# A change to a kernel

A Trainium2 kernel in raw Bass. Each change is traced through the code before it is run; then its result is given, and at the end why.

## The inputs

From the reference program:

~~~python
D_MODEL = 2048
BATCH = 1
SEQ = 256
DEPTH = 2
SB_HEADS = 4
SB_HEAD_DIM = 128
SB_WIDTH = SB_HEADS * SB_HEAD_DIM
Q_BLOCK = 128
SSD_HEADS = 24
SSD_HEAD_DIM = 64
SSD_WIDTH = SSD_HEADS * SSD_HEAD_DIM
SSD_GROUPS = 4
SSD_STATE = 128
SSD_CONV = 4
SSD_CHUNK = 128
SSD_CONV_CH = SSD_WIDTH + 2 * SSD_GROUPS * SSD_STATE
AB_IN = 3 * SB_WIDTH + SSD_WIDTH + SSD_CONV_CH + SSD_HEADS
AB_SPLITS = [SB_WIDTH, 2 * SB_WIDTH, 3 * SB_WIDTH, 3 * SB_WIDTH + SSD_WIDTH, 3 * SB_WIDTH + SSD_WIDTH + SSD_CONV_CH]
AB_OUT = SB_WIDTH + SSD_WIDTH
LRU_WIDTH = 1536
LRU_BLOCK = 128
LRU_BLOCKS = LRU_WIDTH // LRU_BLOCK
LRU_CONV = 4
LRU_C = 8.0
S5_GROUPS = 32
S5_GROUP_CH = 16
S5_WIDTH = S5_GROUPS * S5_GROUP_CH
S5_STATE = 64
S5_CHUNK = 128
CD_IN = 2 * LRU_WIDTH + S5_WIDTH
CD_OUT = LRU_WIDTH + S5_WIDTH
D_FF = 4096
FFN_CONV = 3
EPS = 1e-6
N_EVEN = (DEPTH + 1) // 2
N_ODD = DEPTH // 2
kernel_name = 'hybrid_sb_ssd_rglru_s5_trunk'
~~~

The reference program's inputs, by name, type and shape:

~~~text
x: float32 [1, 256, 2048]
norm_mix: float32 [2, 2048]
norm_ffn: float32 [2, 2048]
norm_final: float32 [2048]
ab_w_in: float32 [1, 2048, 5656]
ab_conv_w: float32 [1, 4, 2560]
ab_conv_b: float32 [1, 2560]
ab_dt_bias: float32 [1, 24]
ab_a_log: float32 [1, 24]
ab_d_skip: float32 [1, 24]
ab_ssd_norm: float32 [1, 1536]
ab_w_out: float32 [1, 2048, 2048]
cd_w_in: float32 [1, 2048, 3584]
cd_conv_w: float32 [1, 4, 1536]
cd_conv_b: float32 [1, 1536]
cd_w_a: float32 [1, 12, 128, 128]
cd_b_a: float32 [1, 1536]
cd_w_i: float32 [1, 12, 128, 128]
cd_b_i: float32 [1, 1536]
cd_lambda: float32 [1, 1536]
cd_log_dt: float32 [1, 32]
cd_a_re: float32 [1, 32, 64]
cd_a_im: float32 [1, 32, 64]
cd_b_re: float32 [1, 32, 64, 16]
cd_b_im: float32 [1, 32, 64, 16]
cd_c_re: float32 [1, 32, 16, 64]
cd_c_im: float32 [1, 32, 16, 64]
cd_d_skip: float32 [1, 512]
cd_w_glu: float32 [1, 512, 512]
cd_b_glu: float32 [1, 512]
cd_w_out: float32 [1, 2048, 2048]
ffn_w_up: float32 [2, 2048, 8192]
ffn_conv_w: float32 [2, 3, 4096]
ffn_conv_b: float32 [2, 4096]
ffn_w_down: float32 [2, 4096, 2048]
~~~

## The kernel

This version passes the check below. Parts that the changes do not touch are left out, as marked.

~~~python
from contextlib import ExitStack
import concourse.bass as bass
from concourse import mybir
ALU = mybir.AluOpType
ACT = mybir.ActivationFunctionType
F32 = mybir.dt.float32
F32R = mybir.dt.float32r
P = 128
TOK = 256
TT = TOK // P
D = 2048
KT = D // P
COLS = 512
FT = COLS // P
HK = 2
RING = 4
EPS = 1e-6
SB_HEADS, SB_DH = 4, 128
SSD_HEADS, SSD_P, SSD_GROUPS, SSD_N, SSD_CONV = 24, 64, 4, 128, 4
SSD_W = SSD_HEADS * SSD_P
XT = SSD_W // P
RH = SSD_HEADS // SSD_GROUPS
LRU_W, LRU_CONV, LRU_C = 1536, 4, 8.0
LT = LRU_W // P
# ... lines 25 to 28 left out
DFF, FFN_CONV = 4096, 3
HT = DFF // P
# ... lines 31 to 43 left out
NPARAM = _at
# ... lines 45 to 67 left out
PER_GROUP = KT // HK
DT_UNITS = 2
CHUNKS = D // COLS
AB_UNITS = sum(DT_UNITS if k == "dt" else PER_GROUP for k, _ in AB_GROUPS)
CD_UNITS = PER_GROUP * len(CD_GROUPS)
CD_STEPS = GATE_AT[-1] + 7
OUT_UNITS = CHUNKS * PER_GROUP
UP_ITERS = DFF // COLS
UP_UNITS = UP_ITERS * 2 * PER_GROUP
DOWN_PER = HT // HK
DOWN_UNITS = CHUNKS * DOWN_PER
U_AB = 0
U_OUT0 = U_AB + AB_UNITS
U_UP0 = U_OUT0 + OUT_UNITS
U_DOWN0 = U_UP0 + UP_UNITS
U_CD = U_DOWN0 + DOWN_UNITS
U_OUT1 = U_CD + CD_UNITS
U_UP1 = U_OUT1 + OUT_UNITS
U_DOWN1 = U_UP1 + UP_UNITS
U_END = U_DOWN1 + DOWN_UNITS
AB_ACCS = sum({"dt": 1, "v": TT}.get(k, FT) for k, _ in AB_GROUPS)
CD_ACCS = FT * len(CD_GROUPS)
OUT_ACCS = CHUNKS * TT
UP_ACCS = UP_ITERS * 2 * FT
A_AB = 0
A_OUT0 = A_AB + AB_ACCS
A_UP0 = A_OUT0 + OUT_ACCS
A_DOWN0 = A_UP0 + UP_ACCS
A_CD = A_DOWN0 + OUT_ACCS
A_OUT1 = A_CD + CD_ACCS
A_UP1 = A_OUT1 + OUT_ACCS
A_DOWN1 = A_UP1 + UP_ACCS
A_END = A_DOWN1 + OUT_ACCS
# ... lines 101 to 103 left out
D_DOWN0 = D_OUT0 + CHUNKS
D_CD = D_DOWN0 + CHUNKS
D_OUT1 = D_CD + (FT - 1) * len(CD_GROUPS)
D_DOWN1 = D_OUT1 + CHUNKS
A_NORM = [0, A_UP0, A_CD, A_UP1, A_END]
H_AB = 0
H_UP0 = H_AB + AB_ACCS - TT
H_CD = H_UP0 + 2 * UP_ITERS
H_UP1 = H_CD + CD_ACCS
GELU_C = 0.7978845608028654
GELU_K = 0.044715
TWO_PI = (6.28125, 0.0019350051879882812, 3.01991598196e-07)
ROUND = 12582912.0
def trunk(nc, t, out):
    def at(name, shape, dtype, offset):
        return nc.alloc_sbuf_tensor_at(name, shape, dtype, offset=offset)
    KB = 1024
    base = 16512
    raw = at("raw", [P, RING, HK * COLS], F32, base)
    w_hi = at("w_hi", [P, RING, HK * COLS], F32R, base + 16 * KB)
    w_lo = at("w_lo", [P, RING, HK * COLS], F32R, base + 32 * KB)
    res = at("res", [P, TT, D], F32, base + 48 * KB)
    y = at("y", [P, KT, 2, TOK], F32R, base + 64 * KB)
    hff = at("hff", [P, HT, 2, TOK], F32R, base + 96 * KB)
    cat = hff
    mix2 = base + 128 * KB
    xn = at("xn", [P, TT, D], F32, mix2)
    c0 = base + 160 * KB
    params = at("params", [P, NPARAM], F32, c0)
    ident = at("ident", [P, P], F32, c0 + 2304)
    ones = at("ones", [P, P], F32, c0 + 2304 + 512)
# ... lines 135 to 141 stand in the diff
    c8 = at("c8", [P, LT], F32, c1 + 384)
    parity = at("parity", [P, 2], F32, c1 + 448)[:, :]
    strips = at("strips", [P, 8], F32, c1 + 480)[:, :]
# ... lines 145 to 149 left out
    tmp = at("tmp", [P, FT, TOK], F32, mix1 + 32 * KB)
# ... lines 151 to 183 left out
    g_fin = at("g_fin", [P, D], F32, mix1)
    with ExitStack() as ctx:
        ps = ctx.enter_context(nc.psum_tensor("ps", [P, 8, COLS], F32))
        def sem(name):
            return ctx.enter_context(nc.semaphore(name))
        raw_loaded = [sem(f"raw_loaded{n}") for n in range(RING)]
        hi_ready, lo_ready, unit_used = sem("hi_ready"), sem("lo_ready"), sem("unit_used")
        acc_done, acc_free, half_copied = sem("acc_done"), sem("acc_free"), sem("half_copied")
        x_loaded, rows_loaded, small_loaded = sem("x_loaded"), sem("rows_loaded"), sem("small_loaded")
# ... lines 193 to 199 stand in the diff
        xtap0, xconv, xact, z_act = sem("xtap0"), sem("xconv"), sem("xact"), sem("z_act")
        dt_abs, dt_exp, dt_w, dt_ln, dt_a, cs_ready = (
            sem("dt_abs"), sem("dt_exp"), sem("dt_w"), sem("dt_ln"), sem("dt_a"), sem("cs_ready"))
        cs_turned, cs_t_ready, x_turned, xdt_ready = (
            sem("cs_turned"), sem("cs_t_ready"), sem("x_turned"), sem("xdt_ready"))
        cb_done, cb_free, cs_spread, decay_ready, decay_cut, m_ready, yh_done, ys_ready = (
            sem("cb_done"), sem("cb_free"), sem("cs_spread"), sem("decay_ready"), sem("decay_cut"),
            sem("m_ready"), sem("yh_done"), sem("ys_ready"))
        sq_ready, sq_summed, gn_ms, gn_sd, gn_rstd = (
            sem("sq_ready"), sem("sq_summed"), sem("gn_ms"), sem("gn_sd"), sem("gn_rstd"))
        o_ready, o_hi, o_lo = sem("o_ready"), sem("o_hi"), sem("o_lo")
        zs_done, ln_ready, sp_ready, sp_cut, zs_full, w_exp, w_cut, att_done = (
            sem("zs_done"), sem("ln_ready"), sem("sp_ready"), sem("sp_cut"),
# ... lines 213 to 227 left out
        gfin_loaded, out_ready, stored = sem("gfin_loaded"), sem("out_ready"), sem("stored")
# ... lines 229 to 238 left out
        def plus(n, it, per):
            return n if it is None else it * per + n
        def flat(b):
            return b[:, :, :].rearrange("p a b -> p (a b)")
        def pcol(name, n):
            return params[:, COL[name] + n:COL[name] + n + 1]
        block = ctx.enter_context(nc.Block())
        @block.sync
        def _(sp):
# ... lines 248 to 267 left out
            def out_proj(u, w, per):
                with sp.Fori(0, CHUNKS) as i:
                    for k in range(per):
                        load(u + k, w[:, HK * k:HK * k + HK, bass.ds(i * COLS, COLS)], i, per)
            def up_proj(u, w):
                with sp.Fori(0, UP_ITERS) as i:
                    for part in range(2):
                        for k in range(PER_GROUP):
                            load(u + part * PER_GROUP + k,
                                 w[:, HK * k:HK * k + HK, bass.ds(i * COLS + (1 - part) * DFF, COLS)],
                                 i, 2 * PER_GROUP)
            x_rows = t["x"][0].rearrange("(tt p) d -> p tt d", p=P)
            for tt in range(TT):
                sp.dma_start(res[:, tt, :], x_rows[:, tt, :]).then_inc(x_loaded, 16)
# ... lines 282 to 285 left out
            in_proj(U_CD, w_cd, CD_GROUPS)
            out_proj(U_OUT1, w_out[1], PER_GROUP)
            up_proj(U_UP1, w_up[1])
            out_proj(U_DOWN1, w_down[1], DOWN_PER)
        @block.tensor
        def _(pe):
            def unit(u, it=None, per=0):
# ... lines 293 to 303 stand in the diff
                        pe.matmul(ps[:, bank0 + f, :], half(w_hi, u)[:, kk, cols],
                                  y[:, kt, :, :].rearrange("p a b -> p (a b)"),
                                  start=kt == 0, stop=False)
                        mm = pe.matmul(ps[:, bank0 + f, 0:TOK], half(w_lo, u)[:, kk, cols], y[:, kt, 0, :],
                                       start=False, stop=kt == KT - 1)
                mm.then_inc(unit_used, 1)
            def tm_unit(u, k, per_acc, lhs, banks, it=None, per=0):
                unit(u, it, per)
                for tt in range(TT):
                    for kk in range(HK):
                        kt = HK * k + kk
                        hi = lhs[:, kt, 0, tt * P:tt * P + P]
                        lo = lhs[:, kt, 1, tt * P:tt * P + P]
                        pe.matmul(banks(tt), hi, half(w_hi, u)[:, kk, :], start=kt == 0, stop=False)
                        pe.matmul(banks(tt), hi, half(w_lo, u)[:, kk, :], start=False, stop=False)
                        mm = pe.matmul(banks(tt), lo, half(w_hi, u)[:, kk, :], start=False,
                                       stop=kt == HK * per_acc - 1)
                    if k == per_acc - 1 and tt < TT - 1:
                        mm.then_inc(acc_done, 1)
                mm.then_inc(unit_used, 1)
            def dt_units(u, a):
                for k in range(DT_UNITS):
                    unit(u + k)
                    if k == 0:
                        pe.wait_ge(acc_free, a - FT + 1)
                    for kk in range(KT // 2):
                        kt = k * KT // 2 + kk
                        w = [parts[:, (u + k) % RING, kk * P:kk * P + P] for parts in (w_hi, w_lo)]
                        pe.matmul(ps[:, a % FT, :], w[0], y[:, kt, :, :].rearrange("p a b -> p (a b)"),
# ... lines 333 to 363 stand in the diff
                for n in range(PT):
                    rows = min(P, NPARAM - n * P)
                    mm = pe.transpose(ps[:, n // 4, (n % 4) * P:(n % 4) * P + rows], prow[0:rows, n, :],
                                      ident[0:rows, 0:rows])
                mm.then_inc(rows_turned, 1)
                pe.wait_ge(params_ready, 1)
            def turn_dt():
                pe.wait_ge(cs_ready, 1)
                for tt in range(TT):
                    pe.transpose(ps[:, 4, tt * 32:tt * 32 + SSD_HEADS], dts[:, tt * P:tt * P + P],
                                 ident[0:SSD_HEADS, 0:SSD_HEADS])
                    mm = pe.transpose(ps[:, 4, 64 + tt * 32:64 + tt * 32 + SSD_HEADS], cs[:, tt * P:tt * P + P],
                                      ident[0:SSD_HEADS, 0:SSD_HEADS])
                mm.then_inc(cs_turned, 1)
            def turn_x(n):
                if n == 0:
                    pe.wait_ge(xact, 5)
                tt, q = n % TT, n // TT
                if n >= 2:
                    pe.wait_ge(xdt_ready, n - 1)
                for j in range(4):
                    mm = pe.transpose(ps[:, 5 + n % 2, j * P:j * P + P],
                                      xbc[:, 4 * q + j, tt * P:tt * P + P], ident[:, :])
                mm.then_inc(x_turned, 1)
            def ssd_spread(n):
# ... lines 389 to 401 left out
                for j in range(2):
                    h = 2 * n + j
                    mm = pe.matmul(ps[:, 5, j * TOK:j * TOK + TOK],
# ... lines 405 to 466 left out
            def mix_ab():
                u, a, m = U_AB, A_AB, 0
                for kind, _ in AB_GROUPS:
                    if kind == "dt":
                        dt_units(u, a)
                        u, a, m = u + DT_UNITS, a + 1, m + DT_UNITS
                        continue
                    if kind == "v":
                        pe.wait_ge(acc_free, a - 2)
                    for k in range(PER_GROUP):
# ... lines 477 to 491 stand in the diff
                        kt = HK * k + kk
                        cols = slice(f * P, f * P + P)
                        pe.matmul(ps[:, bank[f], :], half(w_hi, u)[:, kk, cols],
                                  y[:, kt, :, :].rearrange("p a b -> p (a b)"), start=kt == 0, stop=False)
                        mm = pe.matmul(ps[:, bank[f], 0:TOK], half(w_lo, u)[:, kk, cols], y[:, kt, 0, :],
                                       start=False, stop=kt == KT - 1)
                    if k == PER_GROUP - 1 and f < FT - 1:
                        mm.then_inc(acc_done, 1)
# ... lines 500 to 505 stand in the diff
                                          b_pad[:, ri, 4 * q:4 * q + 4, :, :].rearrange("p a b c -> p (a b c)"),
                                          ident[:, :])
                for ri in range(2):
                    for q in range(UT):
                        mm = pe.transpose(ps[:, 6 + ri, q * P:q * P + P],
                                          c_pad[:, ri, q, :, :].rearrange("p a b -> p (a b)"), ident[:, :])
                mm.then_inc(s5_turned, 1)
# ... lines 513 to 523 left out
            def s5_in(j):
                q, jj = j // 4, j % 4
                rows = slice(32 * jj, 32 * jj + 32)
# ... lines 527 to 531 left out
                for ri in range(2):
                    mm = pe.matmul(ps[:, 6, ri * TOK:ri * TOK + TOK], bb[rows, ri, q, :], ut[rows, q, :],
                                   start=ri == 0, stop=True, skip_group_check=True)
                mm.then_inc(bu_done, 1)
            def s5_out(j):
                q, jj = j // 4, j % 4
                rows = slice(32 * jj, 32 * jj + 32)
# ... lines 539 to 541 left out
                for ri in range(2):
                    mm = pe.matmul(ps[rows, 7, 0:TOK], cc[:, ri, q, rows], st[:, j % 2, ri, :],
                                   start=ri == 0, stop=ri == 1)
                mm.then_inc(y5_done, 1)
            def glu():
                pe.wait_ge(glu_in, 1)
                pe.wait_ge(glu_loaded, 16)
                for f in range(UT):
                    for k in range(UT):
                        mm = pe.matmul(ps[:, 4 + f, 0:TOK], w_glu[:, k, f * P:f * P + P], ut[:, k, :],
# ... lines 552 to 558 stand in the diff
                        s5_out(j)
                    if m == at_:
                        s5_in(j)
                for g, at_ in enumerate(LRU_AT):
                    if m == at_ + 5:
                        gates(g, (0, 1))
# ... lines 565 to 576 stand in the diff
                kt = HK * k + HK
                if kt <= SB_HEADS:
# ... lines 579 to 584 stand in the diff
                    pe.wait_ge(o_lo, XT + kt)
                else:
                    pe.wait_ge(g5_lo, kt - LT)
# ... lines 588 to 605 stand in the diff
            def link(ins):
                chain[0] += 1
                ins.then_inc(a_chain, 1)
                act.wait_ge(a_chain, chain[0])
            def split(u, it=None, per=0):
                if u >= U_END and it is None:
                    return
                act.wait_ge(raw_loaded[u % RING], plus(16 * (u // RING + 1), it, 16 * per // RING))
# ... lines 614 to 627 stand in the diff
                    for k in range(PER_GROUP - 1):
                        split(u + k + RING, i, 2 * PER_GROUP)
                    act.wait_ge(unit_used, i * 2 * PER_GROUP + (u + PER_GROUP))
                    act.activation(tmp[:, :, :], ps[:, 0:FT, TOK:2 * TOK], ACT.Copy).then_inc(half_copied, 1)
                    split(u + PER_GROUP - 1 + RING, i, 2 * PER_GROUP)
                    act.wait_ge(ffn_conv, i + (done + 1))
                    act.activation(cv[:, :, :], cv[:, :, :], ACT.Silu).then_inc(ffn_act, 1)
                    for k in range(PER_GROUP, 2 * PER_GROUP - 1):
                        split(u + k + RING, i, 2 * PER_GROUP)
                    act.wait_ge(unit_used, i * 2 * PER_GROUP + (u + 2 * PER_GROUP))
                    act.activation(ffn_tv[:, :, :], ps[:, FT:2 * FT, TOK:2 * TOK], ACT.Copy).then_inc(half_copied, 1)
                    split(u + 2 * PER_GROUP - 1 + RING, i, 2 * PER_GROUP)
                    act.wait_ge(ffn_h, i + (done + 1))
                    act.activation(hff[:, bass.ds(i * FT, FT), 0, :], ffn_v[:, :, :], ACT.Copy).then_inc(ffn_hi, 1)
# ... lines 642 to 663 stand in the diff
                    dims = " ".join("abc"[:len(src.shape)])
                    flat = src.rearrange(f"{dims} -> ({dims})").rearrange("(r p) -> r p", p=P)
                    act.dma_start(prow[p:p + m, tile, :], flat[r:r + m, :]).then_inc(rows_loaded, 16)
                act.dma_start(tiny[0:SSD_HEADS, 16:17], t["ab_dt_bias"].rearrange("a h -> h a")).then_inc(small_loaded, 16)
                act.dma_start(tiny[0:SSD_HEADS, 17:18], t["ab_a_log"].rearrange("a h -> h a")).then_inc(small_loaded, 16)
# ... lines 669 to 693 left out
            def ab_step(m):
                for g, at_ in enumerate(CONV_AT):
                    if m == at_ + 1:
# ... lines 697 to 699 left out
                        for f in range(FT):
                            n = FT * g + f
                            ins = act.activation(cv[:, f, :], xbc[:, n, :], ACT.Identity, bias=pcol("ab_conv_b", n),
                                                 scale=pcol("ab_conv_w", (SSD_CONV - 1) * 20 + n))
# ... lines 704 to 732 left out
                for q in range(XT // FT):
                    if m == GNORM_AT + 4 + q:
                        for n in range(FT * q, FT * q + FT):
                            act.wait_ge(o_ready, n + 1)
                            act.activation(cat[:, SB_HEADS + n, 0, :], zg[:, n, :], ACT.Copy).then_inc(o_hi, 1)
# ... lines 738 to 743 left out
            def group(kind, u, a, d, step=None):
                per = DT_UNITS if kind == "dt" else PER_GROUP
                for k in range(per):
                    if k == per - 1 and kind != "v":
                        for f in range(1 if kind == "dt" else FT):
                            if kind == "dt" or f == FT - 1:
                                act.wait_ge(unit_used, u + per)
                            else:
                                act.wait_ge(acc_done, d + f + 1)
                            act.activation(tmp[:, (a + f) % FT, :], ps[:, (a + f) % FT, TOK:2 * TOK], ACT.Copy,
                                           scale=SB_DH ** -0.5 if kind == "q" else 1.0).then_inc(half_copied, 1)
                    split(u + k + RING)
                    if step is not None:
                        step(k)
                return u + per, a + {"dt": 1, "v": TT}.get(kind, FT), d + D_OF.get(kind, FT - 1)
            def mix_ab():
                u, a, d, m = U_AB, A_AB, D_AB, 0
                for kind, _ in AB_GROUPS:
                    u, a, d = group(kind, u, a, d, lambda k: ab_step(m + k))
                    m = u - U_AB
                for h in range(SB_HEADS):
                    act.wait_ge(att_done, h + 1)
                    act.activation(cat[:, h, 0, :], ps[:, 4 + h, 0:TOK], ACT.Copy).then_inc(att_hi, 1)
# ... lines 767 to 812 left out
            def cd_step(m):
                for g, at_ in enumerate(LRU_AT):
                    if m == at_ + 2:
# ... lines 816 to 818 left out
                        for f in range(FT):
                            n = FT * g + f
                            ins = act.activation(cv[:, f, :], xin[:, f, :], ACT.Identity, bias=pcol("cd_conv_b", n),
                                                 scale=pcol("cd_conv_w", (LRU_CONV - 1) * LT + n))
# ... lines 823 to 855 left out
            def mix_cd():
# ... lines 857 to 861 left out
                for f in range(UT):
                    act.wait_ge(glu_done, f + 1)
                    act.activation(s5_gate[:, f, :], ps[:, 4 + f, 0:TOK], ACT.Sigmoid,
                                   bias=pcol("cd_b_glu", f)).then_inc(glu_act, 1)
                for f in range(UT):
                    act.wait_ge(g5_ready, f + 1)
                    act.activation(cat[:, LT + f, 0, :], ut[:, f, :], ACT.Copy).then_inc(g5_hi, 1)
            param_loads()
            for n in range(RING):
# ... lines 871 to 896 stand in the diff
            def mark(ins):
                made[0] += 1
                return ins.then_inc(v_chain, 1)
            def join():
                dve.wait_ge(v_chain, made[0] if base_at[0] is None else base_at[0] + made[0])
            def link(ins):
                mark(ins)
                join()
            def split(u, it=None, per=0):
                if u >= U_END and it is None:
                    return
                dve.wait_ge(hi_ready, plus(u + 1, it, per))
                dve.tensor_tensor(w_lo[:, u % RING, :], raw[:, u % RING, :], w_hi[:, u % RING, :],
                                  ALU.subtract).then_inc(lo_ready, 1)
            def out_proj(u, d, per, last=False):
                n = CHUNKS - 1 if last else CHUNKS
                def add(i, cols, banks, done):
                    for tt in range(TT):
                        if tt < TT - 1:
                            dve.wait_ge(acc_done, plus(d + done + 1, i, 1))
                        else:
                            dve.wait_ge(unit_used, plus(u + (done + 1) * per, i, per))
                        r = res[:, tt, cols]
                        dve.tensor_tensor(r, banks(tt), r, ALU.add).then_inc(acc_free, 1)
                with dve.Fori(0, n) as i:
                    for k in range(per - 1):
                        split(u + k + RING, i, per)
                    add(i, bass.ds(i * COLS, COLS), lambda tt: ps[:, bass.ds(i * TT + tt, 1), :], 0)
                    split(u + per - 1 + RING, i, per)
                if last:
                    for k in range(per - RING):
                        split(u + n * per + k + RING)
                    add(None, slice(n * COLS, D), lambda tt: ps[:, n * TT + tt, :], n)
            def up_proj(u, a, h, layer):
                done = UP_ITERS * layer
                per = 2 * PER_GROUP
                chain0 = made[0]
                with dve.Fori(0, UP_ITERS) as i:
                    base_at[0] = i * 2
                    def weight(tap, f):
                        c = COL["ffn_conv_w"] + (layer * FFN_CONV + tap) * HT + f
                        return params[:, bass.ds(i * FT + c, 1)]
                    for k in range(PER_GROUP - 1):
                        split(u + k + RING, i, per)
                    dve.wait_ge(half_copied, i * 2 + (h + 1))
                    for f in range(FT):
                        dve.tensor_tensor(ffn_g[:, f, :], ps[:, f, 0:TOK], tmp[:, f, :], ALU.add).then_inc(acc_free, 1)
                    dve.wait_ge(acc_free, i * 2 * FT + (a + FT))
                    for f in range(FT):
                        bias = params[:, bass.ds(i * FT + (COL["ffn_conv_b"] + layer * HT + f), 1)]
                        ins = dve.tensor_scalar(cv[:, f, :], ffn_g[:, f, :], weight(2, f), bias, ALU.mult, ALU.add)
                    link(ins)
                    for lag in (1, 2):
                        for f in range(FT):
                            c = cv[:, f, lag:TOK]
                            ins = dve.scalar_tensor_tensor(out=c, in0=ffn_g[:, f, 0:TOK - lag], scalar=weight(2 - lag, f),
# ... lines 953 to 960 stand in the diff
                        dve.tensor_tensor(ffn_v[:, f, :], ps[:, FT + f, 0:TOK], ffn_tv[:, f, :], ALU.add
                                          ).then_inc(acc_free, 1)
                    dve.wait_ge(ffn_act, i + (done + 1))
                    dve.wait_ge(acc_free, i * 2 * FT + (a + 2 * FT))
                    dve.tensor_tensor(ffn_v[:, :, :], ffn_v[:, :, :], cv[:, :, :], ALU.mult).then_inc(ffn_h, 1)
                    split(u + per - 1 + RING, i, per)
                    dve.wait_ge(ffn_hi, i + (done + 1))
                    dve.tensor_tensor(hff[:, bass.ds(i * FT, FT), 1, :], ffn_v[:, :, :],
                                      hff[:, bass.ds(i * FT, FT), 0, :], ALU.subtract).then_inc(ffn_lo, 1)
                assert made[0] - chain0 == 2
# ... lines 971 to 998 stand in the diff
                dve.wait_ge(rows_turned, 1)
                dve.tensor_copy(params[:, 0:COLS], ps[:, 0, :])
                dve.tensor_copy(params[:, COLS:NPARAM], ps[:, 1, 0:NPARAM - COLS]).then_inc(params_ready, 1)
                dve.wait_ge(params_ready, 1)
                dve.wait_ge(consts_ready, 5)
                link(dve.reduce_sum(parity, strips.rearrange("p (k g) -> p g k", g=2), axis=mybir.AxisListType.X))
            def group(kind, u, a, d, h, dst, step=None):
                per = DT_UNITS if kind == "dt" else PER_GROUP
                for k in range(per):
                    if k == per - 1:
                        if kind == "v":
                            for tt in range(TT):
                                if tt < TT - 1:
                                    dve.wait_ge(acc_done, d + tt + 1)
                                else:
                                    dve.wait_ge(unit_used, u + per)
                                dve.tensor_copy(dst(tt), ps[:, (a + tt) % FT, :]).then_inc(acc_free, 1)
                        else:
                            for f in range(1 if kind == "dt" else FT):
                                dve.wait_ge(half_copied, h + f + 1)
                                rows = slice(0, SSD_HEADS) if kind == "dt" else slice(0, P)
                                dve.scalar_tensor_tensor(
                                    out=dst(f), in0=ps[rows, (a + f) % FT, 0:TOK],
                                    scalar=SB_DH ** -0.5 if kind == "q" else 1.0, in1=tmp[rows, (a + f) % FT, :],
                                    op0=ALU.mult, op1=ALU.add).then_inc(acc_free, 1)
                    split(u + k + RING)
                    if step is not None:
                        step(k)
                a += {"dt": 1, "v": TT}.get(kind, FT)
                d += D_OF.get(kind, FT - 1)
                h += {"dt": 1, "v": 0}.get(kind, FT)
                dve.wait_ge(acc_free, a)
# ... lines 1031 to 1328 left out
            def s5_skip(q):
                dve.wait_ge(y5_done, 4 * (q + 1))
                dve.scalar_tensor_tensor(out=ut[:, q, :], in0=ut[:, q, :], scalar=pcol("cd_d_skip", q),
                                         in1=ps[:, 7, 0:TOK], op0=ALU.mult, op1=ALU.add).then_inc(y5_ready, 1)
# ... lines 1333 to 1339 stand in the diff
                        s5_states(j)
                    if m == at_ + S5_OUT + 1 and j % 4 == 3:
                        s5_skip(j // 4)
# ... lines 1343 to 1362 left out
            def mix_cd():
                u, a, d, h = U_CD, A_CD, D_CD, H_CD
                for n, (kind, _) in enumerate(CD_GROUPS):
                    dst = ut if kind == "u" else xin
# ... lines 1367 to 1393 left out
            def link(ins):
                mark(ins)
                pool.wait_ge(g_chain, chain[0])
# ... lines 1397 to 1495 left out
~~~

## The check

Each version is built for the chip and then run in the instruction-level simulator with its race detector on. The run must end, and the outputs must be finite and agree with the reference within bounds. A version can fail by a data race, a semaphore race, a deadlock, NaN or inf, wrong values, a read of memory that it has not written, or a refusal by the build. The simulator fills memory that was never written with NaN and refuses most reads of bytes that still belong to an earlier tile. The race detector takes semaphore waits and drains, with what follows from them, as order. Queue order serves between TensorE's matmuls and transposes, except in the row-tile case below; on another engine it does not order a compute instruction's write after an earlier compute instruction's read, whatever the distance. It also counts as data races, when nothing orders them, two engines on one PSUM bank and 32-partition quadrant, reads included; two matmuls from different row tiles of one tiling mode into one bank and quadrant; and two Pool instructions in which different Q7 cores both read or both write the same 16 partitions, the cores being counted from each operand's start partition. A wait on an engine's compute instruction covers its earlier compute instructions. Most reads of SBUF or PSUM bytes last written under another tensor's name are refused, padding included.

## Change 1, to the kernel above

~~~diff
--- before.py
+++ after.py
@@ -135,7 +135,8 @@
     neg_ones = at("neg_ones", [P, P], F32, c0 + 2304 + 1024)
     neg_tri = at("neg_tri", [P, P], F32, c0 + 2304 + 1536)
     s5p = at("s5p", [P, 26, ST], F32, c0 + 4352)
-    tiny = at("tiny", [P, 64], F32, c0 + 6016)
+    tiny = at("tiny", [P, 56], F32, c0 + 6016)
+    ssq = at("ssq", [P, TT, CHUNKS], F32, c0 + 6240)
     c1 = c0 + 6272
     dt_t = at("dt_t", [P, TT, SSD_HEADS], F32, c1)
     cs_t = at("cs_t", [P, TT, SSD_HEADS], F32, c1 + 192)
@@ -193,7 +194,8 @@
         consts_ready, rows_turned, params_ready = sem("consts_ready"), sem("rows_turned"), sem("params_ready")
         v_chain, a_chain, g_chain = sem("v_chain"), sem("a_chain"), sem("g_chain")
         ssq_ready, ms_ready, sd_ready = sem("ssq_ready"), sem("ms_ready"), sem("sd_ready")
-        rstd_ready, xn_ready, turned = sem("rstd_ready"), sem("xn_ready"), sem("turned")
+        rstd_ready, xn0_ready, xn1_ready, turned = (
+            sem("rstd_ready"), sem("xn0_ready"), sem("xn1_ready"), sem("turned"))
         y_hi_ready, y_lo_ready = sem("y_hi_ready"), sem("y_lo_ready")
         ffn_conv, ffn_act, ffn_h, ffn_hi, ffn_lo = (
             sem("ffn_conv"), sem("ffn_act"), sem("ffn_h"), sem("ffn_hi"), sem("ffn_lo"))
@@ -293,11 +295,13 @@
                 pe.wait_ge(lo_ready, plus(u + 1, it, per))
             def half(parts, u):
                 return parts[:, u % RING, :].rearrange("p (k n) -> p k n", k=HK)
-            def fm_unit(u, k, a, bank0, free_lag, it=None, per=0, aper=0):
+            def fm_unit(u, k, a, bank0, free_lag, it, per, aper, n):
                 unit(u, it, per)
                 for f in range(FT):
+                    if bank0 == 0:
+                        y_made(n, k, f)
                     if k == 0:
-                        pe.wait_ge(acc_free, plus(a + f + 1 - free_lag, it, aper)) if a + f + 1 > free_lag else None
+                        pe.wait_ge(acc_free, plus(a + f + 1 - free_lag, it, aper))
                     for kk in range(HK):
                         kt = HK * k + kk
                         cols = slice(f * P, f * P + P)
@@ -333,31 +337,34 @@
                                   start=kt == 0, stop=False)
                         mm = pe.matmul(ps[:, a % FT, 0:TOK], w[1], y[:, kt, 0, :], start=False, stop=kt == KT - 1)
                     mm.then_inc(unit_used, 1)
-            def out_proj(u, a, per, lhs, ready=None):
-                pe.wait_ge(acc_free, a)
+            def out_proj(u, a, per, lhs, ready, free):
+                pe.wait_ge(acc_free, free)
                 with pe.Fori(0, CHUNKS) as i:
                     def banks(tt):
                         return ps[:, bass.ds(i * TT + tt, 1), :]
                     for k in range(per):
-                        if ready is not None:
-                            ready(k)
+                        ready(k)
                         tm_unit(u + k, k, per, lhs, banks, i, per)
-            def up_proj(u, a):
-                pe.wait_ge(acc_free, a)
+            def up_proj(u, a, n):
                 with pe.Fori(0, UP_ITERS) as i:
                     for part in range(2):
                         for k in range(PER_GROUP):
                             fm_unit(u + part * PER_GROUP + k, k, a + part * FT, part * FT, 2 * FT,
-                                    i, 2 * PER_GROUP, 2 * FT)
+                                    i, 2 * PER_GROUP, 2 * FT, n)
             def norm(n):
-                pe.wait_ge(xn_ready, TT * (n + 1))
-                for kt in range(KT):
-                    if kt >= 4:
-                        pe.wait_ge(y_lo_ready, KT * n + kt - 3)
-                    for tt in range(TT):
-                        mm = pe.transpose(ps[:, 4 + kt % 4, tt * P:tt * P + P], xn[:, tt, kt * P:kt * P + P], ident[:, :])
+                for b in range(KT // 2):
+                    if b % 2 == 0:
+                        pe.wait_ge(xn0_ready, CHUNKS * n + b // 2 + 1)
+                        pe.wait_ge(xn1_ready, CHUNKS * n + b // 2 + 1)
+                    for j in range(2):
+                        kt = 2 * b + j
+                        for tt in range(TT):
+                            mm = pe.transpose(ps[:, b, j * TOK + tt * P:j * TOK + tt * P + P],
+                                              xn[:, tt, kt * P:kt * P + P], ident[:, :])
                     mm.then_inc(turned, 1)
-                pe.wait_ge(y_lo_ready, KT * (n + 1))
+            def y_made(n, k, f):
+                if f == 0 or k == 0:
+                    pe.wait_ge(y_lo_ready, KT * n + HK * (f if k == 0 else k) + HK)
             def turn_params():
                 pe.wait_ge(consts_ready, 4)
                 pe.wait_ge(rows_loaded, 16 * len(list(param_pieces())))
@@ -477,15 +484,17 @@
                         if kind == "v":
                             tm_unit(u + k, k, PER_GROUP, y, lambda tt: ps[:, (a + tt) % FT, :])
                         else:
-                            fm_rot(u + k, k, a, [(a + f) % FT for f in range(FT)])
+                            fm_rot(u + k, k, a, [(a + f) % FT for f in range(FT)], 0 if m == 0 else None)
                         ab_step(m + k)
                     u, a, m = u + PER_GROUP, a + (TT if kind == "v" else FT), m + PER_GROUP
                 pe.wait_ge(acc_free, A_OUT0)
                 for h in range(SB_HEADS):
                     attend(h)
-            def fm_rot(u, k, a, bank):
+            def fm_rot(u, k, a, bank, n=None):
                 unit(u)
                 for f in range(FT):
+                    if n is not None:
+                        y_made(n, k, f)
                     if k == 0 and a + f + 1 > FT:
                         pe.wait_ge(acc_free, a + f + 1 - FT)
                     for kk in range(HK):
@@ -500,6 +509,7 @@
                 mm.then_inc(unit_used, 1)
             def s5_turn():
                 pe.wait_ge(s5_pads, 2)
+                pe.wait_ge(y_lo_ready, 3 * KT)
                 for ri in range(2):
                     for q in range(UT):
                         mm = pe.transpose(ps[:, 4 + ri, q * P:q * P + P],
@@ -552,7 +562,7 @@
                                        start=k == 0, stop=k == UT - 1)
                     mm.then_inc(glu_done, 1)
             def cd_step(m):
-                if m == 2:
+                if m == 3:
                     s5_turn()
                 for j, at_ in enumerate(S5_AT):
                     if m == at_ + S5_OUT:
@@ -565,12 +575,11 @@
                     if m == at_ + 6:
                         gates(g, (2, 3))
             def mix_cd():
-                pe.wait_ge(acc_free, A_CD)
                 for n in range(len(CD_GROUPS)):
                     a = A_CD + FT * n
                     for k in range(PER_GROUP):
                         m = PER_GROUP * n + k
-                        fm_rot(U_CD + m, k, a, [(a + f) % FT for f in range(FT)])
+                        fm_rot(U_CD + m, k, a, [(a + f) % FT for f in range(FT)], 2 if n == 0 else None)
                         cd_step(m)
                 glu()
             def ab_ready(k):
@@ -579,6 +588,8 @@
                     pe.wait_ge(att_lo, kt)
                 else:
                     pe.wait_ge(o_lo, kt - SB_HEADS)
+            def ffn_ready(layer, k):
+                pe.wait_ge(ffn_lo, UP_ITERS * layer + HK * k // FT + 1)
             def cd_ready(k):
                 kt = HK * k + HK
                 if kt <= LT:
@@ -588,18 +599,16 @@
             turn_params()
             norm(0)
             mix_ab()
-            out_proj(U_OUT0, A_OUT0, PER_GROUP, cat, ab_ready)
+            out_proj(U_OUT0, A_OUT0, PER_GROUP, cat, ab_ready, A_OUT0)
             norm(1)
-            up_proj(U_UP0, A_UP0)
-            pe.wait_ge(ffn_lo, UP_ITERS)
-            out_proj(U_DOWN0, A_DOWN0, DOWN_PER, hff)
+            up_proj(U_UP0, A_UP0, 1)
+            out_proj(U_DOWN0, A_DOWN0, DOWN_PER, hff, lambda k: ffn_ready(0, k), A_DOWN0 - FT)
             norm(2)
             mix_cd()
-            out_proj(U_OUT1, A_OUT1, PER_GROUP, cat, cd_ready)
+            out_proj(U_OUT1, A_OUT1, PER_GROUP, cat, cd_ready, A_OUT1)
             norm(3)
-            up_proj(U_UP1, A_UP1)
-            pe.wait_ge(ffn_lo, 2 * UP_ITERS)
-            out_proj(U_DOWN1, A_DOWN1, DOWN_PER, hff)
+            up_proj(U_UP1, A_UP1, 3)
+            out_proj(U_DOWN1, A_DOWN1, DOWN_PER, hff, lambda k: ffn_ready(1, k), A_DOWN1 - FT)
         @block.scalar
         def _(act):
             chain = [0]
@@ -614,14 +623,25 @@
                 if u >= RING:
                     act.wait_ge(unit_used, plus(u - RING + 1, it, per))
                 act.activation(w_hi[:, u % RING, :], raw[:, u % RING, :], ACT.Copy).then_inc(hi_ready, 1)
-            def out_proj(u, per, last=False):
+            def squares(i, free, count):
+                if free is not None:
+                    act.wait_ge(acc_free, free)
+                    act.wait_ge(ssq_ready, count)
+                for tt in range(TT):
+                    act.activation(tmp[:, 2 * tt:2 * tt + 2, :].rearrange("p a b -> p (a b)"),
+                                   res[:, tt, bass.ds(i * COLS, COLS)], ACT.Square,
+                                   accum_out=ssq[:, tt, bass.ds(i, 1)]).then_inc(ssq_ready, 1)
+            def out_proj(u, a, per, n_norm, last=False):
                 n = CHUNKS - 1 if last else CHUNKS
+                count = TT * CHUNKS * n_norm
                 with act.Fori(0, n) as i:
                     for k in range(per):
                         split(u + k + RING, i, per)
+                    squares(i, i * TT + (a + TT), i * TT + count)
                 if last:
                     for k in range(per - RING):
                         split(u + n * per + k + RING)
+                    squares(n, a + CHUNKS * TT, count + TT * n)
             def up_proj(u, a, layer):
                 done = UP_ITERS * layer
                 with act.Fori(0, UP_ITERS) as i:
@@ -642,22 +662,33 @@
             def norm(n):
                 if n == 0:
                     act.wait_ge(x_loaded, 32)
-                else:
-                    act.wait_ge(acc_free, A_NORM[n])
-                act.activation(xn[:, 0, :], res[:, 0, :], ACT.Square, accum_out=tiny[:, 0:1]).then_inc(ssq_ready, 1)
+                    for i in range(CHUNKS):
+                        if i:
+                            act.wait_ge(ssq_ready, TT * i)
+                        squares(i, None, None)
                 act.wait_ge(ms_ready, n + 1)
                 act.activation(tiny[:, 4:6], tiny[:, 2:4], ACT.Sqrt).then_inc(sd_ready, 1)
                 act.wait_ge(rstd_ready, n + 1)
-                act.activation(xn[:, 0, :], res[:, 0, :], ACT.Copy, scale=tiny[:, 6:7]).then_inc(xn_ready, 1)
                 if n == 4:
                     return
+                def scale(c):
+                    cols = slice(c * COLS, (c + 1) * COLS)
+                    act.activation(xn[:, 0, cols], res[:, 0, cols], ACT.Copy, scale=tiny[:, 6:7]).then_inc(xn0_ready, 1)
+                def highs(b):
+                    act.wait_ge(turned, KT // 2 * n + b + 1)
+                    name = ("norm_mix", "norm_ffn")[n % 2]
+                    for j in range(2):
+                        kt = 2 * b + j
+                        act.activation(y[:, kt, 0, :], ps[:, b, j * TOK:(j + 1) * TOK], ACT.Copy,
+                                       scale=pcol(name, KT * (n // 2) + kt)).then_inc(y_hi_ready, 1)
                 if n == 0:
                     act.wait_ge(params_ready, 1)
-                name = ("norm_mix", "norm_ffn")[n % 2]
-                for kt in range(KT):
-                    act.wait_ge(turned, KT * n + kt + 1)
-                    act.activation(y[:, kt, 0, :], ps[:, 4 + kt % 4, 0:TOK], ACT.Copy,
-                                   scale=pcol(name, KT * (n // 2) + kt)).then_inc(y_hi_ready, 1)
+                scale(0)
+                for c in range(CHUNKS):
+                    if c + 1 < CHUNKS:
+                        scale(c + 1)
+                    highs(2 * c)
+                    highs(2 * c + 1)
             def param_loads():
                 for name, r, tile, p, m in param_pieces():
                     src = t[name]
@@ -871,26 +902,27 @@
                 split(n)
             norm(0)
             mix_ab()
-            out_proj(U_OUT0, PER_GROUP)
+            out_proj(U_OUT0, A_OUT0, PER_GROUP, 1)
             norm(1)
             bc_loads()
             load_gate_weights(0)
             up_proj(U_UP0, A_UP0, 0)
-            out_proj(U_DOWN0, DOWN_PER)
+            out_proj(U_DOWN0, A_DOWN0, DOWN_PER, 2)
             norm(2)
             mix_cd()
-            out_proj(U_OUT1, PER_GROUP)
+            out_proj(U_OUT1, A_OUT1, PER_GROUP, 3)
             norm(3)
             up_proj(U_UP1, A_UP1, 1)
-            out_proj(U_DOWN1, DOWN_PER, last=True)
-            act.wait_ge(acc_free, A_END)
+            out_proj(U_DOWN1, A_DOWN1, DOWN_PER, 4, last=True)
             act.dma_start(g_fin[:, :], t["norm_final"].rearrange("(a d) -> a d", a=1).broadcast_to([P, D])
                           ).then_inc(gfin_loaded, 16)
             norm(4)
             for tt in range(TT):
-                act.wait_ge(out_ready, tt + 1)
-                act.dma_start(out[0, tt * P:tt * P + P, :], xn[:, tt, :]).then_inc(stored, 16)
-            act.wait_ge(stored, 16 * TT)
+                for c in range(CHUNKS):
+                    act.wait_ge(out_ready, CHUNKS * tt + c + 1)
+                    act.dma_start(out[0, tt * P:tt * P + P, c * COLS:(c + 1) * COLS],
+                                  xn[:, tt, c * COLS:(c + 1) * COLS]).then_inc(stored, 16)
+            act.wait_ge(stored, 16 * TT * CHUNKS)
         @block.vector
         def _(dve):
             made, base_at = [0], [None]
@@ -953,8 +985,9 @@
                                                            in1=c, op0=ALU.mult, op1=ALU.add)
                         if lag == 1:
                             link(ins)
+                            split(u + PER_GROUP - 1 + RING, i, per)
                     ins.then_inc(ffn_conv, 1)
-                    for k in range(PER_GROUP - 1, per - 1):
+                    for k in range(PER_GROUP, per - 1):
                         split(u + k + RING, i, per)
                     dve.wait_ge(half_copied, i * 2 + (h + 2))
                     for f in range(FT):
@@ -971,28 +1004,27 @@
                 made[0] = chain0 + 2 * UP_ITERS
                 base_at[0] = None
             def norm(n):
-                if n == 0:
-                    dve.wait_ge(x_loaded, 32)
-                else:
-                    dve.wait_ge(acc_free, A_NORM[n])
-                link(dve.tensor_tensor_reduce(xn[:, 1, :], res[:, 1, :], res[:, 1, :], 1.0, 0.0, ALU.mult, ALU.add,
-                                              accum_out=tiny[:, 1:2]))
-                dve.wait_ge(ssq_ready, n + 1)
+                dve.wait_ge(ssq_ready, TT * CHUNKS * (n + 1))
+                link(dve.reduce_sum(tiny[:, 0:2], ssq[:, :, :], axis=mybir.AxisListType.X))
                 dve.tensor_scalar(tiny[:, 2:4], tiny[:, 0:2], 1.0 / D, EPS, ALU.mult, ALU.add).then_inc(ms_ready, 1)
                 dve.wait_ge(sd_ready, n + 1)
                 dve.reciprocal(tiny[:, 6:8], tiny[:, 4:6]).then_inc(rstd_ready, 1)
                 dve.wait_ge(rstd_ready, n + 1)
-                dve.tensor_scalar(xn[:, 1, :], res[:, 1, :], tiny[:, 7:8], None, ALU.mult).then_inc(xn_ready, 1)
                 if n == 4:
-                    dve.wait_ge(xn_ready, TT * 5)
                     dve.wait_ge(gfin_loaded, 16)
                     for tt in range(TT):
-                        dve.tensor_tensor(xn[:, tt, :], xn[:, tt, :], g_fin[:, :], ALU.mult).then_inc(out_ready, 1)
+                        for c in range(CHUNKS):
+                            cols = slice(c * COLS, (c + 1) * COLS)
+                            dve.scalar_tensor_tensor(out=xn[:, tt, cols], in0=res[:, tt, cols], scalar=tiny[:, 6 + tt:7 + tt],
+                                                     in1=g_fin[:, cols], op0=ALU.mult, op1=ALU.mult).then_inc(out_ready, 1)
                     return
+                for c in range(CHUNKS):
+                    cols = slice(c * COLS, (c + 1) * COLS)
+                    dve.tensor_scalar(xn[:, 1, cols], res[:, 1, cols], tiny[:, 7:8], None, ALU.mult).then_inc(xn1_ready, 1)
                 name = ("norm_mix", "norm_ffn")[n % 2]
                 for kt in range(KT):
-                    dve.wait_ge(y_hi_ready, KT * n + kt + 1)
-                    dve.scalar_tensor_tensor(out=y[:, kt, 1, :], in0=ps[:, 4 + kt % 4, 0:TOK],
+                    dve.wait_ge(y_hi_ready, KT * n + kt // 2 * 2 + 2)
+                    dve.scalar_tensor_tensor(out=y[:, kt, 1, :], in0=ps[:, kt // 2, kt % 2 * TOK:(kt % 2 + 1) * TOK],
                                              scalar=pcol(name, KT * (n // 2) + kt), in1=y[:, kt, 0, :],
                                              op0=ALU.mult, op1=ALU.subtract).then_inc(y_lo_ready, 1)
             def param_columns():
@@ -1333,7 +1365,7 @@
             def cd_step(m):
                 if m == 0:
                     s5_inputs()
-                if m == 3:
+                if m == 4:
                     s5_matrices()
                 for j, at_ in enumerate(S5_AT):
                     if m == at_ + 1:
~~~

### Trace

1. The diff, in order.
 - `tiny` shrinks to 56 columns. New `ssq` [P,2,4] sits at c0+6240.
 - Semaphore `xn_ready` becomes `xn0_ready` and `xn1_ready`.
 - PE `fm_unit` gains `y_made` when `bank0 == 0`, and loses its guard on the acc_free wait.
 - PE `out_proj` takes `ready` and `free`. `up_proj` and `mix_cd` lose their opening acc_free waits.
 - PE `norm` uses banks 0 to 7, two kt per bank, with `turned` 8 per norm, and loses its last y_lo wait.
 - `s5_turn` moves to m=3 with a y_lo wait. `ffn_ready` replaces the whole ffn_lo wait.
 - ACT gets `squares`, writing `tmp` and `ssq` per chunk. Its `norm` scales xn row tile 0 by chunks.
 - Output DMAs become eight. DVE moves one split, its `norm` reduces `ssq`, the final multiply is fused, and `s5_matrices` moves to m=4.

2. Space. `tiny` is 56*4 = 224 bytes, 6016+224 = 6240. `ssq` is 2*4*4 = 32 bytes, ending at 6272 = c1. There is no overlap. Printed `tiny` columns reach 18; the other uses are left out.

3. ssq writers. Each `squares` adds 2 to ssq_ready, 8 per norm. In norm(0) ACT waits x_loaded 32, then ssq_ready 2, 4, 6 before i=1, 2, 3. In OUT0 count=8, so the waits are 8, 10, 12, 14, each exactly the total so far. DOWN0 starts at 16, OUT1 at 24. DOWN1 has count 32, and its peeled chunk waits 32+6 = 38. DVE waits 8, 16, 24, 32, 40. Each wait needs every earlier increment and ACT is the only incrementer, so no semaphore race arises. All columns of `ssq` are written before `dve.reduce_sum(tiny[:, 0:2], ssq...)`, which gives [P,2] from the innermost axis.

4. Does `squares` read res too soon? Trip i waits acc_free at a+2i+2. DVE adds increment acc_free twice per chunk, so chunk i is complete. Trip 0 of OUT0 waits A_OUT0+2; the peeled chunk of DOWN1 waits A_DOWN1+8 = A_END. DVE meanwhile adds to other columns.

5. Does `tmp` still have readers when `squares` writes it? DVE reads of tmp in `group` and `up_proj` carry acc_free increments below those totals, so the wait covers them. Between trips the ssq_ready wait orders the overwrite. The next ACT copy into tmp follows ms_ready, which DVE gives after waiting ssq_ready. At norm(0) tmp is new in this role; whether `prow` shares its bytes is in left-out lines.

6. Could the new acc_free wait deadlock ACT? ACT issues all splits of the trip, to RING units ahead, before it. DVE `add` needs unit_used of this trip, which needs splits already issued, and DVE splits k up to per-2 before `add`. The peeled case issues per-RING splits first, then waits. No cycle forms.

7. Small tiny values. DVE rewriting tiny[0:2] comes after the earlier norm's sd_ready wait, which follows ms_ready. tiny[6:8] is rewritten only after ACT's and DVE's scales, whose xn0_ready and xn1_ready fed PE, then `turned`, y_hi_ready and DVE. `ssq` is rewritten after ACT's ms_ready wait.

8. PE norm. For b=0, 1 chunk 0 is needed (kt 0 to 3 = columns 0 to 511), waits 4n+1; b=2 waits 4n+2; b=6 waits 4n+4. ACT does scale(0), scale(1), highs(0), highs(1), scale(2), highs(2), so each `turned` it awaits (8n+b+1) depends only on scales already issued. DVE issues all four xn1 scales before its y_hi waits. There is no deadlock.

9. Bank hazards in norm. Did DVE finish adding from banks 0 to 7 before transposes write them? ACT's last squares waited the full acc_free, before xn0_ready. At n=0 banks 0 and 1 held the parameters; PE waits `params_ready` first. ACT reads bank b for both j; DVE waits 16n+2(kt//2)+2, so both reads have ended before DVE touches the bank.

10. Do the first matmuls hit banks still being read? `y_made` at k=0 waits 16n+2f+2: f=0 gives bank 0 freed and y tiles 0, 1; f=3 gives 8, bank 3 freed. At k=1, f=0 it waits 16n+4, tiles 2, 3; k=7 waits 16n+16. Part 1 uses banks 4 to 7 after that. In later trips the wait is already met.

11. The removed guard in `fm_unit`. a is A_UP0 or A_UP1, well above 8, so trip 0 waits a+f-7, already met. At trip 1, part 0, it waits a+f+1, the bank's previous accumulation.

12. mix_ab gives `y_made` only to a feature-major group with m=0. Could dt or v be first? AB_GROUPS is left out. `dt_units` waits `a - FT + 1` and v waits `a - 2` unguarded, negative values at a=0, while `fm_rot` guards its own. That points to fm_rot being first, though it does not prove it. By the second group y_lo_ready 16 has been waited.

13. mix_cd. Group 0 calls y_made(2, ...). `s5_turn` writes banks 4 to 7 at m=3 when only y_lo 40 is implied by the units; the new `pe.wait_ge(y_lo_ready, 3 * KT)` = 48 closes that. DVE `s5_matrices` at m=4 follows s5_turn. DVE step 4 needs PE unit 4 done, through its split's hi_ready; PE step 3 waits only on norm work and the pads. `s5_in` reads `ut`, a group result written no earlier than k=7, so it cannot sit at m=3 or below. The schedule stays acyclic on the printed lines.

14. DOWN0 starts with free = A_DOWN0-4, so the last part-1 sums in banks 4 to 7 may still be read. Trip 0 writes banks 0 and 1, trip 1 banks 2 and 3. `ffn_ready` at k waits 2k//4+1: k=0 gives 1, k=7 gives 4, k=15 gives 8. By the end of trip 0 ffn_lo is 8, after DVE's reads of banks 4 to 7, and trip 2 is the first to write them. Tiles 2k, 2k+1 come from up trip 2k//4, so hff is ready too. Layer 1 adds 8.

15. The DVE split. k=7 now comes between lag 1 and lag 2, before ffn_conv. ACT issues split k=7 before it waits ffn_conv, so it is met. Split order stays 0..7, 8..14, 15, and `link` is still called twice, matching the assert.

16. Ending. `g_fin` is loaded after squares waited A_END. DVE writes xn chunks with res * rstd * g_fin, a legal two-tensor form with a [P,1] scalar. out_ready counts 1 to 8 match the DMA waits; `stored` ends at 16*8 = 128, as waited.

17. Operands of `squares`: 512 fp32 in and out per lane, [P,1] accumulator at a register offset. The Trainium skill's "ScalarE activation tables: per-element evaluation and per-set limits" gives the accumulator as a sum of fp32 results along the free dim, which fits. Register offsets elsewhere serve ACT outputs.

18. Weighing. No fault follows from the printed lines. The riskiest new access is the early start of matmuls into banks 0 to 3 and of s5_turn into 4 to 7, closed by `y_made` and the y_lo wait of 48. Remaining doubt lies in left-out layouts around `tmp` and in the first AB group. The forecast is a pass.

Verdict before the run: it passes the check (chance of passing: 80 in 100).

### Result

The version failed with a data race.

~~~text
PsumBankConflict: PSUM bank conflict (core 0): PE WRITE(ps) and the earlier DVE READ(ps) both use PSUM bank 3, partitions 0-31, and nothing orders them: the earlier instruction is DVE instruction #836 and engine PE is only synchronized with DVE instructions through #830.
Prior Instruction I-9072 : DVE TensorScalarPtr wait:S[y_hi_ready]>=40 out=[dt.float32r@y_53_set+3840:[[8192, 128], [1, 256]]] in=[dt.float32@ps_set+1792:[[4096, 128], [1, 256]], dt.float32@params_56_set+23:[[568, 128], [1, 1]], dt.float32r@y_53_set+3584:[[8192, 128], [1, 256]]] op0=AluOpType.mult reverse0=False op1=AluOpType.subtract reverse1=False apply_transpose=False is_tensor_scalar_addr=False is_scalar_tensor_tensor=True is_tensor_tensor_scan=False negate_second_output=False  update:S[y_lo_ready]++1
Current Instruction I-3871 :  PE Matmult wait:S[acc_free]>=120 out=[dt.float32@ps_set+1536:[[4096, 128], [1, 512]]] in=[dt.float32r@y_53_set:[[8192, 128], [1, 512]], dt.float32r@w_hi_50_set+2048:[[4096, 128], [1, 128]]] start_tensor_calc=True stop_tensor_calc=False tile_size=(128, 128) tile_position=(0, 0) 
~~~

## Trying a fix

The current instruction is a PE matmul on bank 3 (1536 = 3*512) reading `y` tile 0 with an `acc_free` wait of 120. In `fm_rot` at k=0, f=0 that wait is a-3, so a = A_CD = 123, and `(a + f) % FT` gives banks 3, 0, 1, 2. The prior instruction is DVE's `norm(2)` read at 1792 in bank 3, kt=7, which brings `y_lo_ready` to 40. `y_made(2, 0, 0)` waits only 34, kt=1, six DVE instructions earlier. The change's `HK * (f if k == 0 else k)` takes f for the bank, which step 10 also assumed. The k=0 wait must follow the bank written. `fm_rot` already holds `bank[f]`; `fm_unit` calls with `bank0 == 0`, where f is the bank.

~~~diff
--- before.py
+++ after.py
@@ -300,5 +300,5 @@
                 for f in range(FT):
                     if bank0 == 0:
-                        y_made(n, k, f)
+                        y_made(n, k, f, bank0 + f)
                     if k == 0:
                         pe.wait_ge(acc_free, plus(a + f + 1 - free_lag, it, aper))
@@ -363,7 +363,7 @@
                                               xn[:, tt, kt * P:kt * P + P], ident[:, :])
                     mm.then_inc(turned, 1)
-            def y_made(n, k, f):
+            def y_made(n, k, f, bank):
                 if f == 0 or k == 0:
-                    pe.wait_ge(y_lo_ready, KT * n + HK * (f if k == 0 else k) + HK)
+                    pe.wait_ge(y_lo_ready, KT * n + HK * (bank if k == 0 else k) + HK)
             def turn_params():
                 pe.wait_ge(consts_ready, 4)
@@ -495,5 +495,5 @@
                 for f in range(FT):
                     if n is not None:
-                        y_made(n, k, f)
+                        y_made(n, k, f, bank[f])
                     if k == 0 and a + f + 1 > FT:
                         pe.wait_ge(acc_free, a + f + 1 - FT)
~~~

The mix_cd waits at k=0 become 40, 34, 36 and 38, so bank 3 is entered only after tile 7's DVE read, and the ACT reads precede that through `y_hi_ready`. Every wait still covers tiles 0 and 1, and the later k waits are unchanged. DVE reaches 48 without needing any of these matmuls, so no deadlock is added. The remaining risk is a fault further on in mix_cd, likely around the moved `s5_turn` or left-out layouts. Chance of passing: 86 in 100.

The patched version passed the check.

The run confirms that the k=0 wait, taken from `bank[f]`, orders bank 3, and that no later fault shows in the check; the patched version was not run on a chip. It cures the fault. It gives up part of the early start: the first matmul of `mix_cd` now waits 40 instead of 34, eight tiles instead of two, and the waits of 34, 36 and 38 that follow are already met by then. The calls from `fm_unit` wait as before.

## Why change 1 failed

The deciding rule, that two engines on one bank and 32-partition quadrant must be ordered, is in the check and in the Trainium skill's "PSUM — Partial Sum Buffer". Before the change, the last `pe.wait_ge(y_lo_ready, KT * (n + 1))` of PE `norm` protected these lines. A chip would be exposed too: that page gives `PSUM_COLLISION`, and the `start=kt == 0` matmul can overwrite transposes still to be read.

The trace in hindsight. Step 13 went wrong: "Group 0 calls y_made(2, ...)" was accepted without computing its banks. Step 10 had proved "f=3 gives 8, bank 3 freed" with bank equal to f. That holds for `fm_unit`, whose bank is `bank0 + f` with `bank0` 0, and for a first AB group at `A_AB = 0`. It was carried over to `fm_rot`, where the caller rotates the banks.

The widths that are printed give the rotation without the message: 3*512 + 1536 + 2560 columns make 11 groups of 512, one of them v with 2 accumulators, plus dt with 1. That is 43 for `AB_ACCS`, so `A_CD` is 43 + 8 + 64 + 8 = 123, and 123 % 4 = 3.

Step 18 then said "No fault follows from the printed lines", which was false, and named `y_made` as the closing line for the early matmuls into banks 0 to 3; for the CD start it did not close bank 3. The old closing wait held back every later matmul, whatever the rotation, and banks 0 to 3 were not used by PE `norm` at all. Step 13 checked what takes the place of that wait for `s5_turn`, but not for the first `fm_rot` writes of `mix_cd`. The patched version supplies that check with `bank[f]`.

To carry over. When one full wait is split into per-bank waits, compute the bank each caller really writes, with the running accumulator count reduced modulo the number of banks in its rotation (here `FT`) where it rotates, and compare it with the bank the wait's count assumes.
